# A change to a kernel

A Trainium2 kernel in Tile for eight cores. Each change is traced through the code before it is run; then its result is given, and at the end why.

## The inputs

From the reference program:

~~~python
D_MODEL = 1024
BATCH = 1
SEQ = 512
DEPTH = 1
D_MIX = D_MODEL
C_CONV = D_MIX // 2
C_POOL = D_MIX - C_CONV
CONV_HEADS = 8
CONV_WIDTH = 31
POOL_WINDOWS = (2, 4, 8, 16)
N_POOL_GROUPS = len(POOL_WINDOWS)
POOL_GROUP = C_POOL // N_POOL_GROUPS
D_IN = 2 * C_CONV + C_POOL
D_FF = ((8 * D_MODEL // 3 + 255) // 256) * 256
RMS_EPS = 1e-6
LN_EPS = 1e-5
DEPTH_2 = 2
CHUNK = 64
Q_BLOCK = 128
N_A_LAYERS = DEPTH_2 // 2
N_B_LAYERS = DEPTH_2 - N_A_LAYERS
HEAD_DIM = 64
FOX_HEADS = D_MODEL // HEAD_DIM
DIFF_HEADS = D_MODEL // (2 * HEAD_DIM)
DIFF_V_DIM = 2 * HEAD_DIM
D_FF_2 = 2816
CONV_WIDTH_2 = 3
ROPE_THETA = 10000.0
RMS_EPS_2 = 1e-5
DN_ALPHA = (2 * DEPTH_2) ** 0.25
DN_BETA = (8 * DEPTH_2) ** -0.25
_drawn_inputs = setup_float32
def setup_float32(seed=0):
    out = dict(first_inputs(seed))
    for name, value in second_inputs(seed + 1).items():
        if name != "x":
            out[name + "_2"] = value
    return out
def setup_float32(seed=0):
    import zlib
    import numpy as np
    out = dict(_drawn_inputs(seed))
    spreads = {}
    factors = {'b_in': 5.846, 'ln_b': 5.491, 'b_subln_g_2': 8.0, 'ffn_conv_b_2': 6.331}
    for name, (base, spread) in spreads.items():
        noise = np.random.default_rng([zlib.crc32(name.encode()), seed]).standard_normal(out[name].shape)
        drawn = base * np.exp(spread * noise) if base else spread * noise
        out[name] = __import__('jax').numpy.asarray(drawn.astype(out[name].dtype))
    for name, factor in factors.items():
        out[name] = (out[name] * factor).astype(out[name].dtype)
    return out
def setup_inputs():
    return {k: jnp.asarray(v).astype(jnp.bfloat16) for k, v in setup_float32(0).items()}
~~~

## The kernel

This version passes the check below. Parts that the changes do not touch are left out, as marked.

~~~python
import math
import ml_dtypes
import numpy as np
import concourse.bass as bass
from concourse import mybir
BF = mybir.dt.bfloat16
F32 = mybir.dt.float32
I32 = mybir.dt.int32
A = mybir.AluOpType
ACT = mybir.ActivationFunctionType
AX = mybir.AxisListType
GROUPS = [list(range(8))]
# ... lines 13 to 18 left out
def input_shard_spec():
    return {
        "w_gate": (None, None, ALL),
# ... lines 22 to 28 left out
def _const_pack():
    p = np.arange(128)
    ident = np.eye(128)
# ... lines 32 to 36 left out
    ones_c = np.full((128, 128), 1.0 / 512)
# ... lines 38 to 40 left out
    rep = np.tile(np.eye(64), (2, 1))
    first = np.concatenate([ident, ones_d, ones_c, rep], axis=1).astype(ml_dtypes.bfloat16)
# ... lines 43 to 56 left out
def kernel(tc, ins, outs):
    nc = tc.nc
    pid = nc.sync.partition_id()
# ... lines 60 to 68 left out
    with ExitStack() as es:
        wp = es.enter_context(tc.sbuf_pool(name="weights", bufs=1))
        ap = es.enter_context(tc.sbuf_pool(name="acts", bufs=1))
        sp = es.enter_context(tc.sbuf_pool(name="small", bufs=2))
        mixer = ExitStack()
        pm = es.enter_context(tc.psum_pool(name="pm", bufs=5))
        pt = es.enter_context(tc.psum_pool(name="pt", bufs=2))
        pst = es.enter_context(tc.psum_pool(name="pst", bufs=1))
        xp = mixer.enter_context(tc.sbuf_pool(name="mixer", bufs=1))
        ld = nc.sync.dma_start
        es.enter_context(tc.manual_schedule())
        x = ins["x"][0]
        ldp = nc.gpsimd.dma_start
        xin = xp.tile([128, 4, 1024], BF, name="xin")
        for t in range(2):
            ld(out=xin[:, t, :], in_=x[t * 128:(t + 1) * 128, :])
        warm = wp.tile([128, 1], F32, name="warm")
        nc.vector.memset(warm[:], 0.0)
        warm2 = wp.tile([128, 1], F32, name="warm2")
# ... lines 88 to 105 stand in the diff
        for two in range(2):
            ldp(out=rowa[0:15, two * 64:two * 64 + 64], in_=wd2[:, two, bass.ds(pidg * 64, 64)])
        ldp(out=rowa[15:16, 0:64], in_=wdw[30:31, bass.ds(pidg * 64, 64)])
        bi = ins["b_in"][0].rearrange("(s a p) -> a s p", s=3, a=8)
        for two in range(2):
            ldp(out=rowa[16:19, two * 64:two * 64 + 64], in_=bi[bass.ds(pidg, 1)].rearrange("o s p -> (o s) p"))
        ldp(out=rowa[19:20, 0:64], in_=ins["b_dw"][0].rearrange("(a p) -> a p", p=64)[bass.ds(pidg, 1)])
        sel = xp.tile([128, 8], F32, name="sel")
        ld(out=sel[:], in_=c_sel[bass.ds(pid * 128, 128), :])
        icnt = xp.tile([128, 512], F32, name="icnt")
        ld(out=icnt[64:128, :], in_=c_cnt[bass.ds(pid, 1), :].broadcast_to([64, 512]))
# ... lines 117 to 125 stand in the diff
        row_loads = []
        for name, src, n in [
            ("g_ffn", ins["g_ffn"][0], 8), ("g_final", ins["g_final"][:], 8),
            ("lag", ins["ln_attn_g_2"][:, :].rearrange("a b -> (a b)"), 16), ("lab", ins["ln_attn_b_2"][:, :].rearrange("a b -> (a b)"), 16),
            ("lfg", ins["ln_ffn_g_2"][:, :].rearrange("a b -> (a b)"), 16), ("lfb", ins["ln_ffn_b_2"][:, :].rearrange("a b -> (a b)"), 16),
            ("sub", ins["b_subln_g_2"][0], 1),
        ]:
            row_loads.append((nrow, n, src))
            ROW[name] = nrow
            nrow += n
        def load_rows():
            for r, n, src in row_loads:
                ldp(out=rows[r:r + n, :], in_=src.rearrange("(a p) -> a p", p=128))
        def gate(*tiles):
            for t in tiles:
                nc.gpsimd.memset(t, 0.0)
        def alloc_ffn(i, pl):
            return (pl.tile([128, 8, 352], BF, name=f"wg{i}"), pl.tile([128, 8, 352], BF, name=f"wu{i}"),
                    pl.tile([128, 3, 1024], BF, name=f"wd{i}"))
        def load_gu(w, src, half=None):
            gate(w[0:1, 0, 0:1])
            ld(out=w[:], in_=src)
        def load_down(wd, dsrc):
            gate(wd[0:1, 0, 0:1], wd[0:1, 2, 0:1])
            ld(out=wd[:, 0:2, :], in_=dsrc[0:256, :].rearrange("(k p) n -> p k n", p=128))
            ld(out=wd[0:96, 2, :], in_=dsrc[256:352, :])
        kp = lambda t: t.rearrange("(k p) n -> p k n", p=128)
        fwi = ins["ffn_w_in_2"]
        def gusrc(l, part):
            return kp(fwi[l])[:, :, bass.ds(pid * 352 + 2816 * part, 352)]
        ffn_w = [alloc_ffn(0, wp)]
        awi = kp(ins["a_w_in_2"][0])
# ... lines 158 to 165 left out
        wao = wp.tile([128, 1024], BF, name="wao")
        crow = wp.tile([16, 352], BF, name="crow")
        def load_fox():
            gate(wq[0:1, 0, 0:1])
            ld(out=wq[:], in_=awi[:, :, bass.ds(pid * 128, 128)])
            ld(out=wk[:], in_=awi[:, :, bass.ds(pid * 128 + 1024, 128)])
            ld(out=wv[:], in_=awi[:, :, bass.ds(pid * 128 + 2048, 128)])
            ld(out=wao[:], in_=ins["a_w_out_2"][0])
        def load_misc():
            ld(out=wf[:], in_=awi[:, :, bass.ds(pid * 2 + 3072, 2)])
            ld(out=bfx[0:64, :], in_=ins["a_b_f_2"][0:1, 1:2].broadcast_to([64, 1]))
            ld(out=bfx[64:128, :], in_=ins["a_b_f_2"][0:1, 0:1].broadcast_to([64, 1]))
            ld(out=cr[:], in_=c_rest[:, :].rearrange("p (a b) -> p a b", a=3))
            ld(out=cc_[:], in_=c_cols[:, :])
        def load_crow():
            for l in range(2):
                for part in range(2):
# ... lines 183 to 196 stand in the diff
            s[axis] = n
            return u.to_broadcast(s)
        def rs_seed(yi, xv):
            V.tensor_scalar(yi, xv.bitcast(I32), -0.5, RS_SEED, op0=A.mult, op1=A.add)
        def rs_steps(y, t, xv):
            return [
                lambda: V.tensor_tensor(t, y, y, A.mult),
                lambda: V.tensor_tensor(t, t, xv, A.mult),
                lambda: V.scalar_tensor_tensor(t, t, -RS_A, t, op0=A.add, op1=A.mult),
                lambda: V.scalar_tensor_tensor(y, t, RS_B, y, op0=A.add, op1=A.mult),
            ]
        def rsqrt(xv, n, parts=128, between=lambda: None):
            yi = sp.tile([128, n], I32, name="rs_y", tag=f"rs_y{n}")
            rs_seed(yi[:parts], xv)
            between()
            y = yi[:parts].bitcast(F32)
            t = sp.tile([128, n], F32, name="rs_t", tag=f"rs_t{n}")
            for f in rs_steps(y, t[:parts], xv):
                f()
                between()
            return y
        col = wp.tile([128, nrow], F32, name="col")
        cv = lambda name, n, off=0: col[:, ROW[name] + off:ROW[name] + off + n]
# ... lines 220 to 225 left out
        def scatter(src, h):
            dst = ap.tile([128, 256], BF, name=f"R{h}", tag=f"R{h}")
            with tc.collective(replica_groups=GROUPS, shared_outs=[dst[:]], shared_ins=[src], sems=1, stream=f"s{h}") as c:
                inc = c.remote_dma_broadcast_einops(dst[:], src, remote_sem=c.sems[0], reduce="R p S f -> S p f", op=A.add)
                c.wait_inc(c.sems[0], inc, acquire=[dst[:]], acquire_for_writing=[src])
            return dst
        def project(h, w, rhs, ksizes, hook=lambda: None):
            src = ap.tile([128, 8, 256], BF, name=f"src{h}", tag=f"src{h}")
            po = [pm.tile([128, 2, 256], F32, name="po", tag="mm") for _ in range(4)]
            last = len(ksizes) - 1
            for i, kn in enumerate(ksizes):
                if i == last:
                    hook()
                for dm in range(8):
                    nc.tensor.matmul(po[dm // 2][:, dm % 2, :], w(i, kn, dm), rhs(i, kn), start=(i == 0 and dm % 2 == 0), stop=(i == last and dm % 2 == 1))
            for d2 in range(4):
                o = src[:, :, d2 * 64:(d2 + 1) * 64].rearrange("p s (j t) -> p s j t", j=2)
                i_ = po[d2][:].rearrange("p j (s t) -> p s j t", s=8)
                if d2 % 2 == 0:
                    nc.scalar.copy(o, i_)
                else:
                    V.tensor_copy(o, i_)
            return scatter(src[:], h)
        ccol = wp.tile([128, 3, 16], F32, name="ccol")
        def pre_conv():
            crp = pt.tile([128, 3, 16], BF, name="crp", tag="pt")
            nc.gpsimd.memset(ccol[:], 0.0)
            for m, (o, n) in enumerate(FM):
                nc.tensor.transpose(crp[:n, m, :], crow[:, o:o + n], ident[0:16, 0:16])
            nc.scalar.copy(ccol[:, 0:2, :], crp[:, 0:2, :])
            nc.scalar.copy(ccol[0:96, 2, :], crp[0:96, 2, :])
        f2 = lambda t: t.rearrange("p a b -> p (a b)")
        act1 = nc.scalar.activation
        xT = xp.tile([128, 8, 512], BF, name="xT")
        CU = xp.tile([128, 544], BF, name="CU")
        PU = xp.tile([128, 544], BF, name="PU")
        nc.gpsimd.memset(CU[:, 0:30], 0.0)
# ... lines 263 to 272 stand in the diff
            cap = pt.tile([128, 8], BF, name="cag", tag="pt")
# ... lines 274 to 318 stand in the diff
            if i == 1:
                ZP[h] = (pm.tile([128, 2, 256], F32, name="zag", tag="mm"), pm.tile([128, 256], F32, name="zpp", tag="mm"))
# ... lines 321 to 357 stand in the diff
        res = [wp.tile([128, 8, 32], F32, name=f"res{h}") for h in range(2)]
        G = [None, None]
        def finish(h, R, ln, g, b, done):
            eps = 1e-5 if ln else 1e-6
            k = 2 if ln else 1
            st = sp.tile([128, 8, 2, 32], BF, name="st", tag="st8_32")
            ps = pst.tile([128, 2, 32], F32, name="stp", tag="st")
            d = sp.tile([128, 8, 32], F32, name="nd", tag="nd8_32")
            m = sp.tile([128, 32], F32, name="mn", tag="mn32")
            m2 = sp.tile([128, 32], F32, name="m2", tag="m232")
            var = sp.tile([128, 32], F32, name="var", tag="var32")
            yi = sp.tile([128, 32], I32, name="rs_y", tag="rs_y32")
            t = sp.tile([128, 32], F32, name="rs_t", tag="rs_t32")
            y = yi[:].bitcast(F32)
            r = res[h]
            keep = R is None
            P = nc.gpsimd
            def add():
                if keep:
                    pass
                elif ln:
                    V.scalar_tensor_tensor(f2(r[:]), f2(r[:]), ALPHA, R[:], op0=A.mult, op1=A.add)
                else:
                    V.tensor_tensor(r[:], r[:], R[:].rearrange("p (c t) -> p c t", c=8), A.add)
                nc.scalar.activation(st[:, :, 0, :], r[:], ACT.Square)
                if ln:
                    V.tensor_copy(st[:, :, 1, :], r[:])
                else:
                    P.tensor_tensor(d[:], r[:], bc(g, 32), A.mult)
            def stats():
                for c in range(8):
                    nc.tensor.matmul(ps[:, 0:k, :], ones_d, st[:, c, 0:k, :], start=(c == 0), stop=(c == 7))
            def center():
                if ln:
                    V.tensor_copy(m[:], ps[:, 1, :])
                    P.tensor_tensor(d[:], r[:], bc(m[:], 8, 1), A.subtract)
                    P.tensor_tensor(d[:], d[:], bc(g, 32), A.mult)
                else:
                    V.tensor_single_scalar(var[:], ps[:, 0, :], eps, op=A.add)
            def square():
                V.tensor_tensor(m2[:], m[:], m[:], A.mult)
            def var1():
                V.scalar_tensor_tensor(var[:], ps[:, 0, :], eps, m2[:], op0=A.add, op1=A.subtract)
            def var2():
                V.tensor_single_scalar(var[:], var[:], eps, op=A.max)
            def guess():
                rs_seed(yi[:], var[:])
            def result():
                yb = ap.tile([128, 8, 32], BF, name=f"yb{h}", tag=f"yb{h}")
                if ln:
                    V.tensor_tensor(d[:], d[:], bc(y, 8, 1), A.mult)
                    V.tensor_tensor(yb[:], d[:], bc(b, 32), A.add)
                else:
                    V.tensor_tensor(yb[:], d[:], bc(y, 8, 1), A.mult)
                done(h, yb)
                if done is not to_gather:
                    pass
                elif ln:
                    P.tensor_tensor(r[:], d[:], bc(b, 32), A.add)
                elif not keep:
                    P.tensor_tensor(r[:], d[:], bc(y, 8, 1), A.mult)
            return [add, stats, center] + ([square, var1, var2] if ln else []) + [guess] + rs_steps(y, t[:], var[:]) + [result]
# ... lines 420 to 535 stand in the diff
        ffn_w.append(alloc_ffn(1, lp))
        ffn_w.append(alloc_ffn(2, lp))
        bq = kp(ins["b_w_q_2"][0])
        kvw = kp(ins["kv_w_2"][:, :])
        wq2 = lp.tile([128, 8, 2, 64], BF, name="wq2")
        wk2 = lp.tile([128, 8, 2, 64], BF, name="wk2")
        wv2 = lp.tile([128, 8, 128], BF, name="wv2")
        trig = lp.tile([128, 2, 512], F32, name="trig")
        lamt = lp.tile([128, 256], BF, name="lamt")
        wbo = lp.tile([128, 1024], BF, name="wbo")
        def load_diff():
            gate(wk2[0:1, 0, 0, 0:1], wv2[0:1, 0, 0:1], wq2[0:1, 0, 0, 0:1])
            for i in range(2):
                ld(out=wk2[:, :, i, :], in_=kvw[:, :, bass.ds(pid * 64 + 512 * i, 64)])
            ld(out=wv2[:], in_=kvw[:, :, bass.ds(pid * 128 + 1024, 128)])
            for i in range(2):
                ld(out=wq2[:, :, i, :], in_=bq[:, :, bass.ds(pid * 64 + 512 * i, 64)])
        def load_diff2():
            gate(trig[0:1, 0, 0:1], wbo[0:1, 0:1])
            ld(out=trig[:], in_=c_trig[:, :, :])
            ld(out=lamt[:], in_=ins["b_lambda_2"][:, :, :].rearrange("a b c -> a (b c)").broadcast_to([128, 256]))
            ld(out=wbo[:], in_=ins["b_w_out_2"][0])
        def emit(h, yb):
            tp = pt.tile([128, 2, 128], BF, name="fin", tag="pt")
            for q in range(4):
                for j in range(2):
                    nc.tensor.transpose(tp[32 * q:32 * q + 32, j, :], yb[:, 2 * q + j, :], ident, tile_position=(0, 32 * q))
            fo = ap.tile([128, 256], BF, name=f"fo{h}", tag=f"fo{h}")
            V.tensor_copy(fo[:], tp[:].rearrange("p a b -> p (a b)"))
            og = gather(fo[:], h, "o")
            for q in range(4):
                dst = outs[0][0][h * 256:(h + 1) * 256, q * 256:(q + 1) * 256].rearrange("(r t) d -> t r d", t=32)
                ld(out=dst, in_=og[32 * q:32 * q + 32, :, :])
# ... lines 569 to 571 left out
        def hook(n=1):
            for _ in range(n):
                if pending:
                    pending.pop(0)()
        def drain():
            while pending:
                hook()
        def ffn(i, h, conv=None):
            wg, wu, wd = ffn_w[i]
            Gh = G[h]
            hm = ap.tile([128, 3, 256], BF, name=f"hm{h}", tag=f"hm{h}")
            def up(m):
                o, n = FM[m]
                pg = pm.tile([128, 2, 256], F32, name="pg", tag="mm")
                for j, w in enumerate((wg, wu)):
# ... lines 587 to 589 left out
                if conv is not None:
                    nc.scalar.copy(conv[0][:n, m, :, 2 + 256 * h:258 + 256 * h], pg[:n])
                return pg
            def conv3(m, pg):
# ... lines 594 to 597 left out
                cg = pm.tile([128, 2, 256], F32, name="cg", tag="mm")
# ... lines 599 to 602 left out
            def silu(m, cg):
                n = FM[m][1]
                s = sp.tile([128, 256], BF, name="sg", tag="sg", bufs=3)
                if conv is None:
                    nc.scalar.activation(s[:n], cg[:n, 0, :], ACT.Silu)
                else:
                    nc.scalar.activation(s[:n], cg[:n, 0, :], ACT.Silu, bias=ccol[:n, m, conv[1] * 8 + 3:conv[1] * 8 + 4])
                return s
            def mul(m, cg, s):
                n = FM[m][1]
                if conv is None:
                    V.tensor_tensor(hm[:n, m, :], s[:n], cg[:n, 1, :], A.mult)
                else:
                    c = conv[1] * 8 + 7
                    V.scalar_tensor_tensor(hm[:n, m, :], cg[:n, 1, :], ccol[:n, m, c:c + 1], s[:n], op0=A.add, op1=A.mult)
# ... lines 618 to 620 left out
            c0 = conv3(0, p0)
            s0 = silu(0, c0)
# ... lines 623 to 625 left out
            mul(0, c0, s0)
            c1 = conv3(1, p1)
            s1 = silu(1, c1)
            hook(4)
            mul(1, c1, s1)
# ... lines 631 to 633 left out
            mul(2, c2, s2)
            return project(h, lambda i_, kn, dm: wd[:kn, i_, dm * 128:(dm + 1) * 128], lambda i_, kn: hm[:kn, i_, :], [n for _, n in FM], drain)
# ... lines 636 to 641 left out
        def pre_fox():
# ... lines 643 to 646 left out
            nc.scalar.copy(QA[0][64:128, :], selc[64:128].to_broadcast([64, 512]))
            nc.scalar.copy(QA[1][0:64, :], selc[0:64].to_broadcast([64, 512]))
            nc.scalar.copy(wfx[:, :, 0:64], wf[:, :, 1:2].to_broadcast([128, 8, 64]))
            nc.scalar.copy(wfx[:, :, 64:128], wf[:, :, 0:1].to_broadcast([128, 8, 64]))
# ... lines 651 to 653 left out
        def proj(w, Gh, tag="mm"):
            p = pm.tile([128, 256], F32, name="pj", tag=tag)
# ... lines 656 to 658 left out
        def vtrans(vt, dst, h):
            tp = pt.tile([128, 256], BF, name="vtp", tag="pt")
            for tt in range(2):
                nc.tensor.transpose(tp[:, tt * 128:(tt + 1) * 128], vt[:, tt * 128:(tt + 1) * 128], ident)
            nc.scalar.copy(dst(slice(2 * h, 2 * h + 2)), tp[:].rearrange("p (a b) -> p a b", a=2))
        def out_t(O, OT, eng):
            tp = pt.tile([128, 2, 128], BF, name="otp", tag="pt")
            for a in range(2):
                nc.tensor.transpose(tp[:, a, :], O[:, a, :], ident)
            eng(OT[:], tp[:].rearrange("p a b -> p (a b)"))
        def scores(lhsT, rhs, mask, qt):
            n = (qt + 1) * 128
            S = pm.tile([128, 512], F32, name="S", tag="mm")
            if n > 128:
                nc.tensor.matmul(S[:, 0:n - 128], lhsT, rhs(slice(0, n - 128)), start=True, stop=True)
            nc.tensor.matmul(S[:, n - 128:n], lhsT, rhs(slice(n - 128, n)), start=True, stop=False)
            nc.tensor.matmul(S[:, n - 128:n], ident, mask, start=False, stop=True)
# ... lines 676 to 682 left out
        def attend(h, Q, K, mask, pv, post, mid, early):
            units = [(qt, i) for qt in (2 * h, 2 * h + 1) for i in range(2)]
            S, ST, Dn, PT = {}, {}, {}, {}
            def s(u):
                qt, i = units[u]
                S[u] = scores(Q(i, slice(qt * 128, (qt + 1) * 128)), lambda c: K(i, c), mask, qt)
            def kq(u):
                qt, i = units[u]
                ST[u] = pm.tile([128, 512], F32, name="ST", tag="mm")
                for kt in range(qt + 1):
                    nc.tensor.matmul(ST[u][:, kt * 128:(kt + 1) * 128], K(i, slice(kt * 128, (kt + 1) * 128)),
                                     Q(i, slice(qt * 128, (qt + 1) * 128)), start=(kt == 0), stop=False)
                nc.tensor.matmul(ST[u][:, qt * 128:(qt + 1) * 128], mask, ident, start=False, stop=False)
            def mx(u):
                Dn[u] = sp.tile([128, 128], BF, name="Dn", bufs=4)
                V.tensor_scalar(Dn[u][:], ident, rowmax(S[u], units[u][0])[:], None, op0=A.mult)
            def fin(u):
                n = (units[u][0] + 1) * 128
                nc.tensor.matmul(ST[u][:, 0:n].rearrange("p (a b) -> p a b", b=128), ones1[:], bc(Dn[u][:], n // 128, 1), start=False, stop=True)
# ... lines 702 to 708 left out
            mx(0)
            mid()
            mx(1)
# ... lines 712 to 716 left out
            mx(2)
# ... lines 718 to 721 left out
            mx(3)
# ... lines 723 to 735 left out
        def fox(h):
            Gh = G[h]
            hs = slice(h * 256, (h + 1) * 256)
            pf = proj(lambda k: wfx[:, k, :], Gh)
            spl = sp.tile([128, 256], F32, name="spl")
            nc.scalar.activation(spl[:], pf[:], ACT.Softplus, scale=-1.0, bias=bff[:])
            table(ACT.Exp)
            pq = proj(lambda k: wq[:, k, :], Gh)
            V.tensor_tensor_scan(Cc[:, hs], ones512[:, 0:256], spl[:], 0.0 if h == 0 else Cc[:, 255:256], op0=A.mult, op1=A.subtract)
            for i in range(2):
                r = slice(i * 64, i * 64 + 64)
                o = slice(64 - i * 64, 128 - i * 64)
                nc.scalar.mul(QA[i][r, hs], pq[r, :], 0.125)
                V.tensor_copy(KA[i][o, hs], Cc[o, hs])
                lo = slice(96 - i * 64, 97 - i * 64)
                V.tensor_tensor(KA[i][lo, hs], Cc[lo, hs], KA[i][lo, hs], A.subtract)
            pk = proj(lambda k: wk[:, k, :], Gh)
            for i in range(2):
                r = slice(i * 64, i * 64 + 64)
                nc.scalar.copy(KA[i][r, hs], pk[r, :])
# ... lines 756 to 758 left out
            def values():
                pv = proj(lambda k: wv[:, k, :], Gh)
                vt = sp.tile([128, 256], BF, name="vt")
                nc.scalar.copy(vt[:], pv[:])
                tp = pt.tile([128, 2, 2, 64], BF, name="vtp", tag="pt")
                for tt in range(2):
                    nc.tensor.transpose(tp[:, tt].rearrange("p a b -> p (a b)"), vt[:, tt * 128:(tt + 1) * 128], ident)
                nc.scalar.copy(Vt[:, 2 * h:2 * h + 2, :, 0:64], tp[:])
            def pv_(u, unit, PT):
                qt, i = unit
                if u == 0:
                    po[0] = pm.tile([128, 4, 65], F32, name="pO", tag="mm")
                for kt in range(qt + 1):
                    nc.tensor.matmul(po[0][:, u, :], PT[:, kt * 128:(kt + 1) * 128], Vt[:, kt, i, 0:65], start=(kt == 0), stop=(kt == qt))
            def post(a):
# ... lines 774 to 776 left out
                V.tensor_tensor(O[:, a], p[:, :, 0:64], bc(rl[:], 64), A.mult)
            attend(h, lambda i, c: QA[i][:, c], lambda i, c: KA[i][:, c], causal, pv_, post, values, False)
            table(ACT.Silu if h else ACT.Softplus)
            drain()
            out_t(O[:].rearrange("p a b c -> p a (b c)"), OT, nc.scalar.copy)
            return project(h, lambda i_, kn, dm: wao[:, dm * 128:(dm + 1) * 128], lambda i_, kn: OT[:], [128])
        U = lp.tile([128, 3, 2, 514], BF, name="U")
        Dg = [lp.tile([128, 3, 8, 128], BF, name=f"Dg{l}") for l in range(2)]
        def diag(l):
            for m in range(3):
                for j in range(2):
                    for q in range(3):
                        c = l * 8 + j * 4 + q
                        V.tensor_scalar(Dg[l][:, m, j * 4 + q, :], ident, ccol[:, m, c:c + 1], None, op0=A.mult)
# ... lines 791 to 794 left out
        def pre_diff():
# ... lines 796 to 800 left out
            V.tensor_reduce(ls[:], lt[:], axis=AX.X, op=A.add)
            nc.scalar.activation(ls[:], ls[:], ACT.Exp)
            V.scalar_tensor_tensor(nlam[:], ls[:, 1:2], -LAM0, ls[:, 0:1], op0=A.add, op1=A.subtract)
            V.tensor_single_scalar(subg[:], cv("sub", 1), 1.0 - LAM0, op=A.mult)
        Vb = lp.tile([128, 4, 130], BF, name="Vb")
        def rope(p, h, scale, o, eng):
            hs = slice(h * 256, (h + 1) * 256)
            raw = sp.tile([128, 256], BF, name="raw")
            nc.scalar.mul(raw[:], p[:], scale)
            t1 = sp.tile([128, 256], F32, name="t1")
            V.scalar_tensor_tensor(t1[:], p[:], scale, trig[:, 0, hs], op0=A.mult, op1=A.mult)
            def second():
                ps = pm.tile([128, 256], F32, name="psw", tag="mm")
                nc.tensor.matmul(ps[:], perm, raw[:], start=True, stop=True)
                t2 = sp.tile([128, 256], F32, name="t2")
                V.tensor_tensor(t2[:], ps[:], trig[:, 1, hs], A.mult)
                eng.tensor_tensor(o[:, hs], t1[:], t2[:], A.add)
            return second
        def diff(h):
# ... lines 820 to 828 left out
            nc.scalar.copy(vt[:], pv[:])
            OT = ap.tile([128, 256], BF, name=f"OT{h}", tag=f"OT{h}")
            ss = sp.tile([128, 2], F32, name="oss")
# ... lines 832 to 834 left out
            def pv_(u, unit, PT):
                qt, i = unit
                a = u // 2
                if i == 0:
                    po[0] = pm.tile([128, 2, 130], F32, name="pO2", tag="mm")
# ... lines 840 to 843 left out
            def post(a):
# ... lines 845 to 851 left out
                nc.scalar.mul(t[:], p[:, 1, 0:128], r2[:, 1:2])
                V.tensor_tensor(O[:, a, :], t[:], p[:, 0, 0:128], A.add)
                sq = sp.tile([128, 128], F32, name="osq")
                nc.scalar.activation(sq[:], O[:, a, :], ACT.Square, accum_out=ss[:, a:a + 1])
# ... lines 856 to 861 left out
            tp = pt.tile([128, 2, 128], F32, name="otp", tag="pt")
# ... lines 863 to 886 left out
        for i, (compute, fin) in enumerate(stages):
            for h in range(2):
                R = compute(h)
# ... lines 890 to 894 left out
~~~

## The check

Each version is built for the chip and then run in the instruction-level simulator with its race detector on. The run must end, and the outputs must be finite and agree with the reference within bounds. A version can fail by a data race, a semaphore race, a deadlock, NaN or inf, wrong values, a read of memory that it has not written, or a refusal by the build. The simulator fills memory that was never written with NaN and refuses most reads of bytes that still belong to an earlier tile. Tile gives a tile its slot at its first write; tiles of one tag take their slots in the order in which the code first writes them, while other ready work may be reordered; a deadlock over slots is found when the kernel is built. The race detector takes semaphore waits and drains, with what follows from them, as order. Queue order serves between TensorE's matmuls and transposes, except in the row-tile case below; on another engine it does not order a compute instruction's write after an earlier compute instruction's read, whatever the distance. It also counts as data races, when nothing orders them, two engines on one PSUM bank and 32-partition quadrant, reads included; two matmuls from different row tiles of one tiling mode into one bank and quadrant; and two Pool instructions in which different Q7 cores both read or both write the same 16 partitions, the cores being counted from each operand's start partition. A wait on an engine's compute instruction covers its earlier compute instructions. Most reads of SBUF or PSUM bytes last written under another tensor's name are refused, padding included.

## Change 1, to the kernel above

~~~diff
--- before.py
+++ after.py
@@ -88,18 +88,22 @@
         def table(f):
             nc.scalar.activation(warm2[:], warm[:], f)
         table(ACT.Silu)
+        zero = xp.tile([128, 256], BF, name="zero")
+        nc.gpsimd.memset(zero[:], 0.0)
         cf = wp.tile([128, 448], BF, name="cf")
         nc.scalar.dma_start(out=cf[:], in_=c_first[:, :])
         ident, ones_d, ones_c, rep = cf[:, 0:128], cf[:, 128:256], cf[0:64, 256:320], cf[:, 384:448]
-        w_in = xp.tile([128, 8, 3, 64], BF, name="w_in")
-        for i in range(3):
-            ld(out=w_in[:, :, i, :], in_=ins["w_in"][0].rearrange("(k p) n -> p k n", p=128)[:, :, bass.ds(pid * 64 + 512 * i, 64)])
+        w_in = [xp.tile([128, 8, 2, 64], BF, name=f"w_in{i}") for i in range(3)]
+        for i in (1, 0, 2):
+            ld(out=w_in[i][:, :, 0, :], in_=ins["w_in"][0].rearrange("(k p) n -> p k n", p=128)[:, :, bass.ds(pid * 64 + 512 * i, 64)])
         for t in range(2, 4):
             ld(out=xin[:, t, :], in_=x[t * 128:(t + 1) * 128, :])
         rowg = xp.tile([8, 128], BF, name="rowg")
-        rowa = xp.tile([40, 128], BF, name="rowa")
+        rowa = xp.tile([20, 128], BF, name="rowa")
+        rowb = xp.tile([20, 128], BF, name="rowb")
         V = nc.vector
         V.memset(rowa[:], 0.0)
+        V.memset(rowb[:], 0.0)
         ldp(out=rowg[:], in_=ins["g_mix"][0].rearrange("(a p) -> a p", p=128))
         wdw = ins["w_dw"][0]
         wd2 = wdw[0:30, :].rearrange("(j two) c -> j two c", two=2)
@@ -117,9 +121,9 @@
         xo = xp.tile([64, 1024], BF, name="xo")
         for h in range(2):
             ld(out=xo[h * 32:h * 32 + 32, :], in_=x[bass.ds(pid * 32 + h * 256, 32), :])
-        for r, name in ((20, "ln_g"), (28, "ln_b")):
-            nc.gpsimd.dma_start(out=rowa[r:r + 8, 0:64], in_=ins[name][0].rearrange("(a p) -> a p", p=64))
-        nc.gpsimd.dma_start(out=rowa[36:40, :], in_=ins["s_pool"][0].rearrange("(a p) -> a p", p=128))
+        for r, name in ((0, "ln_g"), (8, "ln_b")):
+            nc.gpsimd.dma_start(out=rowb[r:r + 8, 0:64], in_=ins[name][0].rearrange("(a p) -> a p", p=64))
+        nc.gpsimd.dma_start(out=rowb[16:20, :], in_=ins["s_pool"][0].rearrange("(a p) -> a p", p=128))
         rows = wp.tile([128, 128], BF, name="rows")
         ROW = {}
         nrow = 0
@@ -183,14 +187,14 @@
                     r = l * 8 + part * 4
                     ld(out=crow[r:r + 3, :], in_=ins["ffn_conv_w_2"][l][:, bass.ds(pid * 352 + part * 2816, 352)])
                     ld(out=crow[r + 3:r + 4, :], in_=ins["ffn_conv_b_2"][l:l + 1, bass.ds(pid * 352 + part * 2816, 352)])
+        wo_c = xp.tile([128, 4, 1024], BF, name="wo_c")
+        w_pool = xp.tile([128, 8, 128], BF, name="w_pool")
+        wo_p = xp.tile([128, 4, 1024], BF, name="wo_p")
+        ld(out=w_pool[64:128], in_=ins["w_pool"][0].rearrange("g a b -> (g a) b").rearrange("(r q) b -> q r b", q=64))
+        ld(out=wo_p[:], in_=ins["w_out"][0][512:1024, :].rearrange("(k p) n -> p k n", p=128))
+        ld(out=wo_c[:], in_=ins["w_out"][0][0:512, :].rearrange("(k p) n -> p k n", p=128))
         load_misc()
         load_crow()
-        wo_c = xp.tile([64, 8, 1024], BF, name="wo_c")
-        ld(out=wo_c[:], in_=ins["w_out"][0][0:512, :].rearrange("(r q) n -> q r n", q=64))
-        w_pool = xp.tile([128, 8, 128], BF, name="w_pool")
-        ld(out=w_pool[64:128], in_=ins["w_pool"][0].rearrange("g a b -> (g a) b").rearrange("(r q) b -> q r b", q=64))
-        wo_p = xp.tile([128, 4, 1024], BF, name="wo_p")
-        ld(out=wo_p[:], in_=ins["w_out"][0][512:1024, :].rearrange("(k p) n -> p k n", p=128))
         def bc(t, n, axis=2):
             u = t.unsqueeze(axis)
             s = list(u.shape)
@@ -263,10 +267,10 @@
         nc.gpsimd.memset(PU[:, 0:17], 0.0)
         M = [xp.tile([128, 8, 32], BF, name=f"M{h}") for h in range(2)]
         ca = xp.tile([128, 8], F32, name="ca")
-        cb = xp.tile([128, 40], F32, name="cb")
+        cb = xp.tile([128, 20], F32, name="cb")
+        cb2 = xp.tile([128, 20], F32, name="cb2")
         hb = xp.tile([128, 1], F32, name="hb")
         tap = xp.tile([128, 16], F32, name="tap")
-        Wz = xp.tile([128, 8, 3, 2, 64], BF, name="Wz")
         Dc = xp.tile([128, 16, 64], BF, name="Dc")
         Dp = xp.tile([128, 8, 64], BF, name="Dp")
         def prep_g():
@@ -274,45 +278,44 @@
             nc.tensor.transpose(cap[:], rowg[:], ident[0:8, 0:8])
             V.tensor_copy(ca[:, 0:8], cap[:])
         def prep_cols():
-            cap = pt.tile([128, 40], BF, name="cap", tag="pt")
-            nc.tensor.transpose(cap[:], rowa[:], ident[0:40, 0:40])
+            cap = pst.tile([128, 20], BF, name="cap", tag="st")
+            nc.tensor.transpose(cap[:], rowa[:], ident[0:20, 0:20])
             V.tensor_copy(cb[:], cap[:])
             V.tensor_single_scalar(hb[:], cb[:, 17:18], 0.5, op=A.mult)
             V.tensor_single_scalar(tap[:], cb[:, 0:16], 0.5, op=A.mult)
-        def scale_win(k):
-            o = Wz[:, k]
-            i_ = w_in[:, k].unsqueeze(2).to_broadcast([128, 3, 2, 64])
-            if k < 5:
-                V.tensor_scalar(o, i_, ca[:, k:k + 1], None, op0=A.mult)
-            else:
-                nc.scalar.mul(o, i_, ca[:, k:k + 1])
-        onesf = xp.tile([128, 128], F32, name="onesf")
-        nc.gpsimd.memset(onesf[:], 1.0)
-        Rb = xp.tile([128, 512], F32, name="Rb")
-        ssx = [xp.tile([128, 2], F32, name=f"xss{h}") for h in range(2)]
+        def prep_cols2():
+            cap = pst.tile([128, 20], BF, name="cap2", tag="st")
+            nc.tensor.transpose(cap[:], rowb[:], ident[0:20, 0:20])
+            nc.scalar.copy(cb2[:], cap[:])
+        def warm_up(n):
+            wps = pm.tile([128, 256], F32, name="wps", tag="mm")
+            for _ in range(n):
+                nc.tensor.matmul(wps[:], zero[:, 0:128], zero[:], start=True, stop=True)
+        ssx = xp.tile([128, 4], F32, name="xss")
+        ss_ = [xp.tile([128, 1], F32, name=f"xss{t}") for t in range(4)]
+        dr_ = [xp.tile([128, 128], BF, name=f"xdr{t}") for t in range(4)]
         def sq_x(t):
             sq = xp.tile([128, 1024], BF, name="xsq", tag="xsq")
-            act1(sq[:], xin[:, t, :], ACT.Square, accum_out=ssx[t // 2][:, t % 2:t % 2 + 1])
-        def tr_x(t):
-            tp = pt.tile([128, 8, 128], BF, name="xtp", tag="pt")
-            for k in range(8):
-                nc.tensor.transpose(tp[:, k, :], xin[:, t, k * 128:(k + 1) * 128], ident)
-            for q in range(2):
-                V.tensor_copy(xT[:, 4 * q:4 * q + 4, t * 128:(t + 1) * 128], tp[:, 4 * q:4 * q + 4, :])
-        def row_scale(h, between=lambda: None):
-            ss = ssx[h]
+            act1(sq[:], xin[:, t, :], ACT.Square, accum_out=ss_[t][:])
+        def row_scale(t, between=lambda: None):
+            ss = ss_[t]
             V.tensor_scalar(ss[:], ss[:], 1.0 / 1024, 1e-6, op0=A.mult, op1=A.add)
             between()
-            return rsqrt(ss[:], 2, between=between)
-        dg = [xp.tile([128, 2, 128], F32, name=f"dg{h}") for h in range(2)]
-        def row_diag(h, r):
-            for i in range(2):
-                V.tensor_scalar(dg[h][:, i, :], ident, r[:, i:i + 1], None, op0=A.mult)
-        def row_bcast(h):
-            rp = pst.tile([128, 256], F32, name="rp", tag="st")
-            for i in range(2):
-                nc.tensor.matmul(rp[:, i * 128:(i + 1) * 128], onesf[:], dg[h][:, i, :], start=True, stop=True)
-            V.tensor_copy(Rb[:, h * 256:(h + 1) * 256], rp[:])
+            r = rsqrt(ss[:], 1, between=between)
+            V.tensor_scalar(dr_[t][:], ident, r[:], None, op0=A.mult)
+        def tr_x(t):
+            tps = []
+            for q in range(2):
+                tp = pt.tile([128, 4, 128], F32, name="xtp", tag="pt")
+                for k in range(4):
+                    nc.tensor.matmul(tp[:, k, :], xin[:, t, (4 * q + k) * 128:(4 * q + k + 1) * 128], dr_[t][:], start=(k == 0), stop=(k == 3))
+                tps.append(tp)
+            return tps
+        def ev_x(t, tps):
+            ts = slice(t * 128, (t + 1) * 128)
+            for k in range(4):
+                nc.scalar.mul(xT[:, 4 + k, ts], tps[1][:, k, :], ca[:, 4 + k:5 + k])
+            V.tensor_tensor(xT[:, 0:4, ts], tps[0][:], bc(ca[:, 0:4], 128), A.mult)
         ZP = {}
         def zmat(h, i):
             hs = slice(h * 256, (h + 1) * 256)
@@ -321,37 +324,36 @@
             zp, zq = ZP[h]
             o = zp[:, i, :] if i < 2 else zq[:]
             for k in range(8):
-                nc.tensor.matmul(o, Wz[:, k, i].rearrange("p a b -> p (a b)"), xT[:, k, hs], start=(k == 0), stop=(k == 7))
+                nc.tensor.matmul(o, w_in[i][:, k].rearrange("p a b -> p (a b)"), xT[:, k, hs], start=(k == 0), stop=(k == 7))
         def gates(h):
-            hs = slice(h * 256, (h + 1) * 256)
             zp, zq = ZP[h]
-            zs = xp.tile([128, 3, 256], F32, name="zs", tag="zs")
-            R_ = Rb[:, hs]
-            V.tensor_tensor(zs[:, 1, :], zp[:, 1, :], R_, A.mult)
-            act1(zs[:, 1, :], zs[:, 1, :], ACT.Tanh, scale=0.5, bias=hb[:])
-            V.tensor_tensor(zs[:, 0, :], zp[:, 0, :], R_, A.mult)
-            nc.scalar.activation(zs[:, 0, :], zs[:, 0, :], ACT.Identity, bias=cb[:, 16:17])
-            V.tensor_tensor(zs[:, 2, :], zq[:], R_, A.mult)
+            zs = xp.tile([128, 2, 256], F32, name="zs", tag="zs")
+            act1(zs[:, 1, :], zp[:, 1, :], ACT.Tanh, scale=0.5, bias=hb[:])
+            act1(zs[:, 0, :], zp[:, 0, :], ACT.Identity, bias=cb[:, 16:17])
             c = h * 256
-            act1(PU[0:64, c + 16:c + 272], zs[0:64, 2, :], ACT.Identity, bias=cb[0:64, 18:19])
-            act1(PU[64:128, c + 17:c + 273], zs[64:128, 2, :], ACT.Identity, bias=cb[64:128, 18:19])
+            act1(PU[0:64, c + 16:c + 272], zq[0:64, :], ACT.Identity, bias=cb[0:64, 18:19])
             V.scalar_tensor_tensor(CU[0:64, c + 30:c + 286], zs[0:64, 1, :], 1.0, zs[0:64, 0, :], op0=A.add, op1=A.mult)
             V.scalar_tensor_tensor(CU[64:128, c + 29:c + 285], zs[64:128, 1, :], 1.0, zs[64:128, 0, :], op0=A.add, op1=A.mult)
+            V.tensor_scalar(PU[64:128, c + 17:c + 273], zq[64:128, :], cb[64:128, 18:19], None, op0=A.add)
+        VP = {}
         def convs(h):
-            hs = slice(h * 256, (h + 1) * 256)
             c = h * 256
-            vp = pm.tile([128, 2, 256], F32, name="vp", tag="mm")
+            vp = VP[h] = pm.tile([128, 2, 256], F32, name="vp", tag="mm")
+            for j in range(15):
+                nc.tensor.matmul(vp[0:64, 0, :], Dc[:, j, :], CU[:, c + 2 * j:c + 2 * j + 256], start=(j == 0), stop=False)
+            nc.tensor.matmul(vp[0:64, 0, :], Dc[0:64, 15, :], CU[0:64, c + 30:c + 286], start=False, stop=True)
             for j in range(8):
                 nc.tensor.matmul(vp[64:128, 1, :], Dp[:, j, :], PU[:, c + 16 - 2 * j:c + 272 - 2 * j], start=(j == 0), stop=(j == 7),
                                  tile_position=(0, 64))
-            for j in range(15):
-                nc.tensor.matmul(vp[0:64, 0, :], Dc[:, j, :], CU[:, c + 2 * j:c + 2 * j + 256], start=(j == 0), stop=False)
-            nc.tensor.matmul(vp[0:64, 0, :], Dc[0:64, 15, :], CU[0:64, c + 30:c + 286], start=False, stop=True)
+        def conv_send(h):
+            c = h * 256
+            hs = slice(h * 256, (h + 1) * 256)
+            vp = VP[h]
             mx = xp.tile([128, 8, 32], BF, name=f"mx{h}")
             yp = xp.tile([128, 256], F32, name="yp", tag="yp")
+            act1(f2(mx[0:64]), vp[0:64, 0, :], ACT.Identity, bias=cb[0:64, 19:20])
             V.tensor_tensor(yp[64:128], vp[64:128, 1, :], icnt[64:128, hs], A.mult)
             V.tensor_tensor(f2(mx[64:128]), yp[64:128], PU[64:128, c + 17:c + 273], A.subtract)
-            act1(f2(mx[0:64]), vp[0:64, 0, :], ACT.Identity, bias=cb[0:64, 19:20])
             with tc.collective(replica_groups=GROUPS, shared_outs=[M[h][:]], sems=1, stream=f"s{h}") as c_:
                 inc = c_.remote_dma_broadcast_einops(M[h][:], mx[:], remote_sem=c_.sems[0], rearrange="R p S f -> S p R f")
                 c_.wait_inc(c_.sems[0], inc, acquire=[M[h][:]])
@@ -420,116 +422,117 @@
         def to_gather(h, yb):
             G[h] = gather(f2(yb[:]), h, "g")
         def mixout(h):
-            pp = pm.tile([128, 4, 32], F32, name="pp", tag="mm")
             Mc = M[h][0:64]
-            sq = xp.tile([64, 8, 32], BF, name=f"msq{h}")
-            act1(sq[:], Mc, ACT.Square)
-            ps = pst.tile([64, 2, 32], F32, name="mst", tag="st")
-            for i, t in enumerate((Mc, sq[:])):
+            tile = lambda n, sh, dt=F32: xp.tile(sh, dt, name=f"{n}{h}")
+            sq, m, m2, var = tile("msq", [64, 8, 32], BF), tile("mm_", [64, 32]), tile("mm2", [64, 32]), tile("mvar", [64, 32])
+            d, yi, t = tile("md", [64, 8, 32]), tile("mry", [64, 32], I32), tile("mrt", [64, 32])
+            yq, yc = tile("yq", [128, 4, 32], BF), tile("yc", [128, 4, 32], BF)
+            y = yi[:].bitcast(F32)
+            T = {}
+            def a():
+                act1(sq[:], Mc, ACT.Square)
+                ps = T["ps"] = pst.tile([64, 2, 32], F32, name="mst", tag="st")
+                pp = T["pp"] = pm.tile([128, 4, 32], F32, name="pp", tag="mm")
                 for r in range(8):
-                    nc.tensor.matmul(ps[:, i, :], ones_c, t[:, r, :], start=(r == 0), stop=(r == 7))
-            for g in range(4):
-                for i in range(2):
-                    nc.tensor.matmul(pp[:, g, :], w_pool[64:128, 2 * g + i, :], M[h][64:128, 2 * g + i, :], start=(i == 0), stop=(i == 1))
-            m = xp.tile([64, 32], F32, name=f"mm_{h}")
-            V.tensor_copy(m[:], ps[:, 0, :])
-            yield
-            m2 = xp.tile([64, 32], F32, name=f"mm2{h}")
-            V.tensor_tensor(m2[:], m[:], m[:], A.mult)
-            d = xp.tile([64, 8, 32], F32, name=f"md{h}")
-            nc.gpsimd.tensor_tensor(d[:], Mc, bc(m[:], 8, 1), A.subtract)
-            nc.gpsimd.tensor_tensor(d[:], d[:], bc(cb[0:64, 20:28], 32), A.mult)
-            yield
-            var = xp.tile([64, 32], F32, name=f"mvar{h}")
-            V.scalar_tensor_tensor(var[:], ps[:, 1, :], 1e-5, m2[:], op0=A.add, op1=A.subtract)
-            yield
-            V.tensor_single_scalar(var[:], var[:], 1e-5, op=A.max)
-            yield
-            yi = xp.tile([64, 32], I32, name=f"mry{h}")
-            y = yi[:].bitcast(F32)
-            t = xp.tile([64, 32], F32, name=f"mrt{h}")
-            rs_seed(yi[:], var[:])
-            yield
-            yq = xp.tile([128, 4, 32], BF, name=f"yq{h}")
-            V.tensor_tensor(yq[:], pp[:], bc(cb[:, 36:40], 32), A.mult)
-            yield
-            for f in rs_steps(y, t[:], var[:]):
-                f()
-                yield
-            hp = pm.tile([128, 8, 32], F32, name="hp", tag="mm")
-            for k in range(4):
-                for dm in range(8):
-                    nc.tensor.matmul(hp[:, dm, :], wo_p[:, k, dm * 128:(dm + 1) * 128], yq[:, k, :], start=(k == 0 and dm == 0), stop=False)
-            V.tensor_tensor(d[:], d[:], bc(y, 8, 1), A.mult)
-            yield
-            V.tensor_tensor(d[:], d[:], bc(cb[0:64, 28:36], 32), A.add)
-            yc = xp.tile([64, 8, 32], BF, name=f"yc{h}")
-            act1(yc[:], d[:], ACT.Silu)
-            yield
-            for dm in range(8):
+                    nc.tensor.matmul(ps[:, 0, :], ones_c, Mc[:, r, :], start=(r == 0), stop=(r == 7))
+                for g in range(4):
+                    for i in range(2):
+                        nc.tensor.matmul(pp[:, g, :], w_pool[64:128, 2 * g + i, :], M[h][64:128, 2 * g + i, :], start=(i == 0), stop=(i == 1))
                 for r in range(8):
-                    nc.tensor.matmul(hp[:, dm, :], wo_c[:, r, dm * 128:(dm + 1) * 128], yc[:, r, :], start=False, stop=(r == 7 and dm == 7))
-            V.tensor_tensor(res[h][:], hp[:], resx[:, :, h * 32:(h + 1) * 32], A.add)
-            yield
-            for step in finish(h, None, False, cv("g_ffn", 8), None, to_gather)[0:]:
-                step()
-                yield
+                    nc.tensor.matmul(ps[:, 1, :], ones_c, sq[:, r, :], start=(r == 0), stop=(r == 7))
+            def c():
+                V.tensor_tensor(m2[:], m[:], m[:], A.mult)
+                nc.gpsimd.tensor_tensor(d[:], Mc, bc(m[:], 8, 1), A.subtract)
+                nc.gpsimd.tensor_tensor(d[:], d[:], bc(cb2[0:64, 0:8], 32), A.mult)
+            def i():
+                hp = T["hp"] = pm.tile([128, 8, 32], F32, name="hp", tag="mm")
+                for k in range(4):
+                    for dm in range(8):
+                        nc.tensor.matmul(hp[:, dm, :], wo_p[:, k, dm * 128:(dm + 1) * 128], yq[:, k, :], start=(k == 0 and dm == 0), stop=False)
+                V.tensor_tensor(d[:], d[:], bc(y, 8, 1), A.mult)
+            def j():
+                V.tensor_tensor(d[:], d[:], bc(cb2[0:64, 8:16], 32), A.add)
+                dv = d[:].rearrange("p (a b) t -> p a b t", b=2)
+                for b in range(2):
+                    act1(yc[b * 64:b * 64 + 64], dv[:, :, b, :], ACT.Silu)
+            def k():
+                for kk in range(4):
+                    for dm in range(8):
+                        nc.tensor.matmul(T["hp"][:, dm, :], wo_c[:, kk, dm * 128:(dm + 1) * 128], yc[:, kk, :], start=False, stop=(kk == 3 and dm == 7))
+            return [
+                a,
+                lambda: V.tensor_copy(m[:], T["ps"][:, 0, :]),
+                c,
+                lambda: V.scalar_tensor_tensor(var[:], T["ps"][:, 1, :], 1e-5, m2[:], op0=A.add, op1=A.subtract),
+                lambda: V.tensor_single_scalar(var[:], var[:], 1e-5, op=A.max),
+                lambda: rs_seed(yi[:], var[:]),
+                lambda: V.tensor_tensor(yq[:], T["pp"][:], bc(cb2[:, 16:20], 32), A.mult),
+            ] + rs_steps(y, t[:], var[:]) + [
+                i, j, k,
+                lambda: V.tensor_tensor(res[h][:], T["hp"][:], resx[:, :, h * 32:(h + 1) * 32], A.add),
+            ] + finish(h, None, False, cv("g_ffn", 8), None, to_gather)
+        warm_up(22)
         sq_x(0)
-        tr_x(0)
         sq_x(1)
-        tr_x(1)
         prep_g()
-        for k in (0, 5, 1, 6, 2, 7, 3, 4):
-            scale_win(k)
-        r0 = row_scale(0)
+        row_scale(0)
+        tp0 = tr_x(0)
+        row_scale(1)
+        ev_x(0, tp0)
+        sq_x(2)
+        tp1 = tr_x(1)
+        ev_x(1, tp1)
+        V.tensor_copy(w_in[1][:, :, 1, :], w_in[1][:, :, 0, :])
+        nc.gpsimd.tensor_copy(w_in[2][:, :, 1, :], w_in[2][:, :, 0, :])
+        nc.scalar.copy(w_in[0][:, :, 1, :], w_in[0][:, :, 0, :])
+        sq_x(3)
+        row_scale(2)
         zmat(0, 1)
-        tr_x(2)
-        sq_x(2)
+        zmat(0, 0)
         prep_cols()
-        zmat(0, 0)
-        todo = [lambda j=j: V.tensor_tensor(Dc[:, 4 * j:4 * j + 4, :], bc(rep, 4, 1), bc(tap[:, 4 * j:4 * j + 4], 64), A.mult) for j in range(4)]
+        zmat(0, 2)
+        tp2 = tr_x(2)
+        gates(0)
+        row_scale(3)
+        ev_x(2, tp2)
+        for j in range(4):
+            V.tensor_tensor(Dc[:, 4 * j:4 * j + 4, :], bc(rep, 4, 1), bc(tap[:, 4 * j:4 * j + 4], 64), A.mult)
         nc.gpsimd.tensor_tensor(Dp[:], bc(rep, 8, 1), bc(sel[:], 64), A.mult)
         load_rows()
-        def some():
-            if todo:
-                todo.pop(0)()
-        row_diag(0, r0)
-        tr_x(3)
-        sq_x(3)
-        r1 = row_scale(1, some)
-        row_bcast(0)
-        zmat(0, 2)
-        gates(0)
-        row_diag(1, r1)
+        tp3 = tr_x(3)
+        ev_x(3, tp3)
+        convs(0)
+        conv_send(0)
+        load_gu(ffn_w[0][0], kp(ins["w_gate"][0]))
         for i in (1, 0, 2):
             zmat(1, i)
-        row_bcast(1)
+        gates(1)
         xop = pt.tile([128, 8, 64], BF, name="xop", tag="pt")
         for k in range(8):
             nc.tensor.transpose(xop[:, k, :], xo[:, k * 128:(k + 1) * 128], ident[0:64, 0:64])
-        gates(1)
-        convs(0)
-        load_gu(ffn_w[0][0], kp(ins["w_gate"][0]))
+        prep_cols2()
+        resx = xp.tile([128, 8, 64], BF, name="resx")
+        nc.scalar.copy(resx[:], xop[:])
         convs(1)
+        c0, c1 = mixout(0), mixout(1)
+        def run(c, n):
+            for _ in range(n):
+                c.pop(0)()
+        run(c0, 1)
+        conv_send(1)
         load_gu(ffn_w[0][1], kp(ins["w_up"][0]))
         load_down(ffn_w[0][2], ins["w_down"][0])
-        resx = xp.tile([128, 8, 64], BF, name="resx")
-        chains = [mixout(0), mixout(1)]
-        def adv(c_, n=1):
-            for _ in range(n):
-                next(chains[c_], None)
-        adv(0)
         colp = pt.tile([128, 128], BF, name="colp", tag="pt")
         nc.tensor.transpose(colp[:, 0:nrow], rows[0:nrow, :], ident[0:nrow, 0:nrow])
         nc.scalar.copy(col[:], colp[:, 0:nrow])
-        nc.scalar.copy(resx[:], xop[:])
         pre_conv()
-        adv(0, 5)
-        for _ in range(6):
-            adv(0)
-            adv(1)
-        adv(0, 12)
-        adv(1, 30)
+        run(c0, 13)
+        run(c1, 1)
+        run(c0, 2)
+        while c0:
+            run(c1, 1)
+            run(c0, 1)
+        run(c1, len(c1))
         load_fox()
         mixer.close()
         lp = es.enter_context(tc.sbuf_pool(name="late", bufs=1))
~~~

### Trace

1. Hunks in order.
 - Top: `zero` is added. `w_in` becomes three [128,8,2,64] tiles. `rowa` is cut to 20 rows and `rowb` takes 20.
 - Row loads: `ln_g`, `ln_b`, `s_pool` go to `rowb` rows 0, 8, 16.
 - Weights: `wo_c` becomes [128,4,1024], and its loads move before `load_misc`.
 - Columns: `cb` is 20 wide, `cb2` is new, and `Wz` goes. The `cap` tiles move from `pt` to `pst` (tag "st", one bank).
 - x path: `warm_up`, `ss_`, `dr_`, a matmul in place of the transpose, and `ev_x`. `Rb`, `dg`, `onesf` go.
 - gates/convs: the `Rb` multiply goes; `conv_send` is split off.
 - `mixout` becomes a list of steps, and the driver is rewritten.

2. Is `w_in` fully written before `zmat`? Slot 0 of the two-wide axis comes by DMA and slot 1 by copies on DVE, Pool and ACT, all in code before `zmat(0, 1)`. The operand `w_in[i][:, k]` flattens to 128 columns. `zero` is memset before `warm_up(22)` and `wps` has no reader. `ssx` is never touched.

3. Row scaling. `dr_[t]` is `ident` times r per partition, so `xin.T @ dr` gives x transposed, scaled per token. Both operands are bf16 and the output is fp32. Each `xtp` is 4*128*4 = 2048 bytes, one bank. `start=(k == 0)` clears the bank's bits, and k = 1..3 write fresh columns whose bits are clear, so they overwrite, as the Trainium skill's PSUM page states. Rounding r to bf16 costs at most about 0.4 percent per token, in place of the earlier rounding of `Wz`; the gain `g_mix` returns through `ca` in `ev_x`. No gross error of value appears.

4. `pt` slots (two). `cag` is read by `V.tensor_copy(ca...)` before `tr_x(0)` takes both slots. `ev_x(0)` stands before `tr_x(1)`, `ev_x(1)` before `tr_x(2)`, `ev_x(2)` before `tr_x(3)`. Then come `xop` and `colp`, and `xop` is copied to `resx` before `crp`. Every reader stands before the next writer that needs its slot.

5. Bank sharing between engines. In `gates`, ACT reads `zq[0:64]` and DVE `zq[64:128]`: different quadrants. `conv_send` splits `vp` likewise. `ev_x` gives ACT bank `tps[1]` and DVE bank `tps[0]`. In `convs`, the `Dp` start clears only the quadrants of partitions 64 to 127, so swapping the groups harms nothing.

6. Indices. `cb`: taps 0–15, biases 16–18, `b_dw` 19. `cb2`: 0:8, 8:16, 16:20. In `j()`, `dv[:, :, b, :]` takes r = 2a+b into partitions 64b; `wo_c` row k*128+b*64+q is the same channel. `yc` is filled on both halves before `k`. In `a`, the start for `ps[:, 1, :]` clears bits after the column-0 group has ended, and its data stay.

7. `pm` slots (five): `wps`, `zag`/`zpp`, `vp`, `zag`/`zpp`, `vp`, then `pp`, `hp`, `pp`, `hp`. At no point in the code are more than four live. Space falls: `Wz` 6144, `Rb` 2048, `dg` 2048 and half of `wo_c` (8192) go, against growth of about 3 KiB in `w_in`, 1 KiB in `dr_` and 512 bytes in `zero`.

8. The "st" slot, one bank. Its first writes in code order: `cap`, `cap2`, `mst` of chain 0, then those of the two chains interleaved. The list of a chain numbers: a 0, mean copy 1, c 2, var 3, max 4, seed 5, yq 6, steps 7–10, i 11, j 12, k 13, res 14, add 15, stats 16, center 17, guess 18, steps 19–22, result 23.

9. The driver. `run(c0, 1)` and `run(c0, 13)` take c0 through 13. `run(c1, 1)` writes the `mst` of chain 1; chain 0's was last read at its step 3, so that hand-over is clean. `run(c0, 2)` takes 14 and 15. Loop trip 1: c1 step 1 (`V.tensor_copy(m[:], T["ps"][:, 0, :])`), then c0 step 16, `stats`, the first write of `stp`. Trip 2: c1 step 2, then c0 `center`. Trip 3: c1 step 3, `scalar_tensor_tensor(var[:], T["ps"][:, 1, :]...)`.

10. Does `stp` of chain 0 get a slot at trip 1? The only "st" bank is held by chain 1's `mst`, whose last reader is c1 step 3, two trips later. So `stats` on TensorE must wait for that DVE instruction. DVE order as written: c1 mean, c1 `m2`, c0 `center` (`V.tensor_single_scalar(var[:], ps[:, 0, :], eps...)`), c1 var. `center` needs `stats`; `stats` needs the release of `mst`; the release needs c1 var; c1 var stands behind `center` on DVE. That is a cycle in written order.

11. Could reordering break it? c1 var depends only on `ps` and `m2`, so a scheduler free to put it ahead of `center` would escape. The kernel enters `tc.manual_schedule()`, which reads as keeping the written order. The removed driver ran c1 through its sixth segment before `adv(0, 12)` reached c0's `stats`, so `mst` of chain 1 was then already read out. That protection goes with the removed lines.

12. After that point: c1's own `stats` comes after the whole of c0, whose last `stp` read is `center`. No second overlap.

13. Weighing: data paths, banks, indices and space close. The one fault is the "st" slot cycle of step 10, certain if the written order is kept and met when the kernel is built. The forecast is a deadlock, with doubt only over how far the schedule may reorder.

Verdict before the run: it deadlocks (chance of passing: 33 in 100).

### Result

The version deadlocked.

~~~text
concourse.bass_interp.DeadlockException: Deadlock detected!
Tile stp_523 (needed by I-712, InstMatmult from kernel.py::391) is waiting for a slot of tag 'st' of pool 'pst' (bufs=1); all of that tag's slots are held by mst_682.
If the tiles on a line above must be live at the same time, raise bufs= for their tag or give some of them another tag.
Core 0, ins I-713, InstMatmult from kernel.py::391 deadlocked waiting for instruction I-712, InstMatmult from kernel.py::391 to start in instruction I-713
Core 0, ins I-714, InstMatmult from kernel.py::391 deadlocked waiting for instruction I-713, InstMatmult from kernel.py::391 to start in instruction I-714
Core 0, ins I-723, InstTensorScalarPtr from kernel.py::398 deadlocked waiting for instruction I-719, InstMatmult from kernel.py::391 to complete in instruction I-723
Core 0, ins I-724, InstTensorScalarPtr from kernel.py::466 deadlocked waiting for instruction I-723, InstTensorScalarPtr from kernel.py::398 to start in instruction I-724
Core 0, ins I-725, InstTensorScalarPtr from kernel.py::204 deadlocked waiting for instruction I-723, InstTensorScalarPtr from /o
~~~

## Trying a fix

Step 10 found it: stp_523 (I-712, line 391) is chain 0's `stats`, mst_682 is chain 1's tile. I-723 (line 398) is `center`; I-724 (line 466), queued behind it, is chain 1's var, the last reader of mst_682. That read must come before `stats`.

~~~diff
--- before.py
+++ after.py
@@ -528,5 +528,5 @@
         pre_conv()
         run(c0, 13)
-        run(c1, 1)
+        run(c1, 4)
         run(c0, 2)
         while c0:
~~~

Chain 1 now runs steps 0 to 3 before chain 0 reaches 16, so `mst` is read out before `stp` is first written. The loop's eight trips take chain 1 through steps 4 to 11; 12 to 23 follow, with its own `stats` after chain 0's `center`. At most two `pm` tiles, `pp` and `hp` of chain 1, are live there. The remaining risk is a second fault in the rewritten front part that the build error hid. Chance of passing: 85 in 100.

The patched version passed the check.

The run confirms that taking chain 1 through its variance first closes the slot cycle, and it shows no second fault; the patched version was not run on a chip. The patch cures the fault for the check. It moves steps 1 to 3 of chain 1 ahead of chain 0's steps 14 to 16; the loop still interleaves the chains, now from chain 1's step 4. The try's "must come before `stats`" is too strong for the issue order: issuing that read after `stats` but before `center` would do. Moving `run(c1, 1)` until after chain 0's `center` is another place, not run.

## Why change 1 failed

The rule comes from the code and the check's text: `pst` has `bufs=1`, a tile takes its slot at its first write, and the next tile of the tag waits for the holder's last reader. Under `tc.manual_schedule()`, which keeps the written order on each engine, that reader may not stand, on its own engine, behind work that needs the next tile. Before the change, six `adv(1)` calls carried chain 1 past its variance before `adv(0, 12)` reached chain 0's `stats`.

On a chip. The build stops while the instructions are being ordered, so no program exists and nothing reaches a chip.

The trace in hindsight. The forecast was right. Step 10 decided it, with the list indices of step 8 and the driver order of step 9; recounted, the variance at index 3, `stats` at 16 and `center` at 17 hold. Step 11 left open whether `tc.manual_schedule()` keeps the written order; the result shows it kept between these two VectorE instructions, since the variance waits for `center` to start. The patched version passed with nothing but the driver's order changed, which bears the cause out.

To carry over. When a change re-interleaves chains whose tiles share a tag with fewer buffers than the tiles they may hold at once, list first writes and last reads in the order issued, and check that no engine's queue puts the last read of a holder behind work that needs, directly or through other engines, the tile waiting for its slot.
